# A change to a kernel

A Trainium2 kernel in raw Bass. Each change is traced through the code before it is run; then its result is given, and at the end why.

## The inputs

From the reference program:

~~~python
D_MODEL = 2048
BATCH = 1
SEQ = 128
DEPTH = 1
DEC_BATCH = 1
DEC_SEQ = 128
PAST_LEN = 128
GRID_W = 64
GLA_W = D_MODEL // 2
CONV_W = D_MODEL - GLA_W
GLA_HEADS = 4
DV_HEAD = GLA_W // GLA_HEADS
DK_HEAD = DV_HEAD // 2
GLA_DK = GLA_HEADS * DK_HEAD
GATE_RANK = 16
GATE_TAU = 16.0
CHUNK = 64
CONV_K = 31
N_EXPERTS = 16
N_GROUPS = 4
EXPERTS_PER_GROUP = N_EXPERTS // N_GROUPS
TOP_K = 2
MOE_FF = D_MODEL // 2
EXPERT_BLOCK = 128
DEEPNORM_ALPHA = (2 * DEPTH) ** 0.25
DEEPNORM_BETA = (8 * DEPTH) ** -0.25
EPS = 1e-5
V_START = 2 * GLA_DK
V_END = V_START + GLA_W
SPLIT_POINTS = (GLA_DK, 2 * GLA_DK, V_END, V_END + GLA_W, V_END + GLA_W + GATE_RANK, V_END + GLA_W + 2 * GATE_RANK)
IN_COLS = SPLIT_POINTS[-1] + 2 * CONV_W
kernel_name = 'hybrid_gla_conformer_moe_diffusion_step'
~~~

The reference program's inputs, by name, type and shape:

~~~text
x_prompt: float32 [1, 128, 2048]
x_sample: float32 [1, 128, 2048]
state_gla: float32 [1, 1, 2, 4, 128, 256]
c: float32 [1, 2048]
c_ctx: float32 [2048]
w_mod: float32 [1, 2048, 12288]
b_mod: float32 [1, 12288]
w_in: float32 [1, 2048, 5152]
w_gate_up: float32 [1, 2, 16, 512]
b_gate: float32 [1, 2, 512]
gla_norm_g: float32 [1, 1024]
w_dw: float32 [1, 31, 1024]
b_dw: float32 [1, 1024]
conv_ln_g: float32 [1, 1024]
conv_ln_b: float32 [1, 1024]
w_out: float32 [1, 2048, 2048]
ln1_g: float32 [1, 2048]
ln1_b: float32 [1, 2048]
ln2_g: float32 [1, 2048]
ln2_b: float32 [1, 2048]
w_router: float32 [2048, 16]
b_router: float32 [16]
w_e_gate: float32 [1, 16, 2048, 1024]
w_e_up: float32 [1, 16, 2048, 1024]
w_e_down: float32 [1, 16, 1024, 2048]
~~~

## The kernel

This version passes the check below. Parts that the changes do not touch are left out, as marked.

~~~python
from contextlib import ExitStack
import concourse.bass as bass
from concourse import mybir
ALU = mybir.AluOpType
ACT = mybir.ActivationFunctionType
F32 = mybir.dt.float32
I32 = mybir.dt.int32
U32 = mybir.dt.uint32
AX = mybir.AxisListType
P = 128
G = 2
D = 2048
KT = D // P
BANK = 512
NQ = D // BANK
HEADS, DK, DV = 4, 128, 256
HALF = 64
CAP = 128
BLK = 32
NBLK = CAP // BLK
GLA_W = CONV_W = 1024
CC = CONV_W // P
TAPS, PAD = 31, 15
RANK = 16
NE, NGRP, PER = 16, 4, 4
FF = 1024
FT = FF // P
EPS = 1e-5
ALPHA = 2.0 ** 0.25
TAU = 16.0
QSCALE = DK ** -0.5
SLOTS = 8
UNIT = 2048
SEG_UNITS = KT
PASS_UNITS = 8
PASSES_IN = 5
PASS_COL = (4128, 3104, 0, 1024, 2048)
Z_COL = 3072
GATE_BANKS = {1: (1, 2), 0: (2, 3)}
U_BANKS = (5, 6, 0, 5)
H2T_BANKS = (0, 1, 2, 7)
STEP_UNITS = 24
PRE_UNITS = 6 * SEG_UNITS + (PASSES_IN + 2) * PASS_UNITS
MAX_EXTRA = G * P * 2 // (CAP + 1)
NSTEP = NE + MAX_EXTRA
C_ID, C_INCF, C_RESTF, C_INCB, C_RESTB, C_BEFORE, C_ONES, C_IOTA, C_SEL = [P * i for i in range(9)]
C_SUM = C_SEL + 8 * P
C_KEY = C_SUM + 2
C_J = C_KEY + 32
C_EXP = C_J + 16 * MAX_EXTRA
C_OFF = C_EXP + NSTEP + 1
C_END = C_OFF + NSTEP + 1
def hybrid_step(nc, x_prompt, x_sample, state_gla, c, c_ctx, w_mod, b_mod, w_in, w_gate_up, b_gate,
# ... lines 54 to 56 left out
    with ExitStack() as ctx:
        def sb(name, shape, dt=F32):
            return ctx.enter_context(nc.sbuf_tensor(name, shape, dt))
        def sem(name):
            return ctx.enter_context(nc.semaphore(name))
        ps = [ctx.enter_context(nc.psum_tensor(f"bank{i}", [P, BANK], F32)) for i in range(8)]
        ring = sb("ring", [P, SLOTS, UNIT])
        xres = sb("xres", [P, G, D])
        hT = sb("hT", [P, KT, G * P])
        arena = sb("arena", [P, 5 * 2048])
        work = sb("work", [P, 10720])
        const = sb("const", [P, C_END])
        modrow = sb("modrow", [P, 4, BANK])
        lnrow = sb("lnrow", [P, 2, BANK])
        condT = sb("condT", [P, KT, 32])
        gcol = sb("gcol", [P, 3, CC])
# ... lines 73 to 78 left out
        small = sb("small", [P, 64])
        stats = sb("stats", [P, G, NQ, 6])
# ... lines 81 to 83 left out
        def part(t, at, *dims):
            n = 1
            for d in dims:
                n *= d
            v = t[:, at:at + n]
            if len(dims) == 2:
                return v.rearrange("p (a b) -> p a b", a=dims[0])
            if len(dims) == 3:
                return v.rearrange("p (a b c) -> p a b c", a=dims[0], b=dims[1])
            return v
        qk = part(arena, 0, G, 1024)
        vv = part(arena, 2048, G, 1024)
        rs = part(arena, 4096, G, 1024)
        uu = part(arena, 6144, G, 1024)
        convacc = part(arena, 6144, CC, G, P)
        gg = part(arena, 8192, G, 2, BANK)
        wz = part(arena, 0, KT, 32)
        zT = part(arena, 2048, 256)
        wgu = part(arena, 5120, 2, BANK)
        taprow = part(arena, 4096, 1024)
        posb = part(arena, 6144, D)
        rows = arena[0:88, 8192:8192 + P]
        h2 = part(arena, 0, G, D)
        acc = part(arena, 4096, G, D)
        g1b = part(arena, 4096, G, D)
# ... lines 109 to 119 left out
        UW = P + 2 * PAD
# ... lines 121 to 124 left out
        G2b = part(work, 0, G, D)
        B2b = part(work, 4096, G, D)
        XT = part(work, 0, KT, CAP)
# ... lines 128 to 135 left out
        ident = const[:, C_ID:C_ID + P]
        incl = [const[:, C_INCF:C_INCF + P], const[:, C_INCB:C_INCB + P]]
        rest = [const[:, C_RESTF:C_RESTF + P], const[:, C_RESTB:C_RESTB + P]]
        before = const[:, C_BEFORE:C_BEFORE + P]
        ones = const[:, C_ONES:C_ONES + P]
        iota = const[:, C_IOTA:C_IOTA + P]
        pick = lambda g, q: const[:, C_SEL + (2 * q + g) * P:C_SEL + (2 * q + g + 1) * P]
# ... lines 143 to 154 left out
            "xT_ps", "xT_evacuated", "modpart_evacuated", "modcol_ps", "bcol_ready", "modcol_ready",
            "h1_prompt", "h1_sample")]
        seg_out, seg_add, seg_dve = [sem(n) for n in ("seg_out", "seg_added", "seg_evacuated")]
        z_ps, z_ev, gate_ps, gate_out, gate_rdy = [sem(n) for n in (
            "z_ps", "z_evacuated", "gate_ps", "gate_out", "gate_ready")]
        ev = [sem(f"pass{i}_evacuated") for i in range(PASSES_IN)]
        uT_ps, uT_ev, conv_c, back_ps, back_var, back_ev = [sem(n) for n in (
            "uT_ps", "uT_evacuated", "conv_chain", "conv_back_ps", "conv_var", "conv_normed")]
        a_ps, a_exp, a_rdy, at_ps, at_ev, kv_ps, kv_ev, kv2_ps, o_ps, o_sq, o_rdy = [sem(n) for n in (
            "decays_ps", "decays_exp", "qk_decayed", "attn_ps", "attn_masked", "kv_ps", "state_mid", "kv2_ps",
            "o_ps", "o_rms", "o_ready")]
        fin_rdy, state_out = sem("final_state_ready"), sem("state_out")
        yT_ps, yT_ev, cT_ps, cT_ev = [sem(n) for n in ("yT_ps", "yT_evacuated", "cT_ps", "cT_evacuated")]
        bc_ps, bc_ev, row2 = [sem(n) for n in ("bcast_ps", "bcast_evacuated", "ln1_mod_rows")]
        m_ev, ln_v, ln_s, xn_rdy, h2_rdy, h2T_ps, h2T_v, h2T_s, lg_ps = [sem(n) for n in (
            "m_evacuated", "ln1_var", "ln1_sd", "x_normed", "h2_ready", "h2T_ps", "h2T_dve", "h2T_act", "logits_ps")]
        lmax, lexp, sel_rdy, rk_ps, tab_rdy = [sem(n) for n in (
            "logit_max", "logit_exp", "selected", "rank_ps", "steps_ready")]
        dch, ach = sem("dve_chain"), sem("act_chain")
        st_onehot, st_sel, st_gath, st_wTp, st_wN, st_wT, st_xv, st_xa = [sem(n) for n in (
# ... lines 175 to 183 left out
        def pass_bank(p, i):
            return (4 * p + i) % 7
        def pass_end(p):
            return 2 * SEG_UNITS + PASS_UNITS + 2 * PASS_UNITS * p - (1 if p else 0)
        def seg_slice(q):
            return slice(32 * q, 32 * q + 32)
        def for_steps(eng, expert, blocks):
            eng.wait_ge(tab_rdy, 1)
            with eng.Fori(0, NSTEP) as t:
                go = eng.value_load(steps[0:1, 3, bass.ds(t, 1)], min_val=0, max_val=1)
                with eng.If(go > 0):
                    nb = eng.value_load(steps[0:1, 1, bass.ds(t, 1)], min_val=1, max_val=NBLK)
                    b0 = eng.value_load(steps[0:1, 2, bass.ds(t, 1)], min_val=0, max_val=NBLK * NSTEP)
                    expert(t, b0)
                    for v in range(1, NBLK + 1):
                        with eng.If(nb == v):
                            blocks(t, b0, v)
# ... lines 201 to 204 left out
            def unit(dst, src):
                nonlocal n
                if n >= SLOTS:
                    sp.wait_ge(used, n - SLOTS + 1)
                sp.dma_start(dst, src).then_inc(slot[n % SLOTS], 16)
                n += 1
            def segment(s, kts=range(KT)):
                for kt in kts:
                    unit(ring[:, n % SLOTS, :], wmod2[kt * P:(kt + 1) * P, s * D:(s + 1) * D])
            def first_mod(qb):
                for s in range(2):
                    for u in range(4):
                        unit(ring[:, n % SLOTS, :].rearrange("p (i n) -> p i n", i=4),
                             wmod2[u * 512:(u + 1) * 512, s * D + qb * BANK:s * D + (qb + 1) * BANK]
                             .rearrange("(i p) n -> p i n", i=4))
            def wide_pass(w, col, us=range(PASS_UNITS), seg=None, kt0=0):
                for i, u in enumerate(us):
                    unit(ring[:, n % SLOTS, :].rearrange("p (i n) -> p i n", i=2),
                         w[u * 256:(u + 1) * 256, col:col + 1024].rearrange("(i p) n -> p i n", i=2))
                    if seg is not None:
                        segment(seg, [kt0 + i])
# ... lines 226 to 262 left out
            def gates(g):
                for d in range(2):
                    pool.wait_ge(gate_out, 4 * (1 - g) + 2 * d + 2)
                    nc.gpsimd.tensor_tensor(gg[:, g, d, :], gg[:, g, d, :], grelu[:, d, :], ALU.add).then_inc(gate_rdy, 1)
            def add_segment(s):
                pool.wait_ge(seg_out, s - 1)
                nc.gpsimd.tensor_tensor(modrow[:, s - 2, :], modrow[:, s - 2, :], segrow, ALU.add).then_inc(seg_add, 1)
# ... lines 270 to 286 left out
        def _(act):
            n = 0
            def link(ins):
                nonlocal n
                n += 1
                ins.then_inc(ach, 1)
                act.wait_ge(ach, n)
# ... lines 294 to 328 left out
            def evac(p, dst, func):
                act.wait_ge(used, pass_end(p))
                for g in range(G):
                    for hf in range(2):
                        nc.scalar.activation(dst[:, g, hf * BANK:(hf + 1) * BANK],
                                             ps[pass_bank(p, 2 * g + hf)][:, :], func).then_inc(ev[p], 1)
            evac(0, sig, ACT.Sigmoid)
            act.wait_ge(z_ps, 1)
            nc.scalar.copy(zT[0:32, :], ps[6][0:32, 0:256]).then_inc(z_ev, 1)
            def gates(g, banks):
                if g == 0:
                    act.wait_ge(gate_rdy, 2)
                for d in range(2):
                    dst = gg[:, g, d, :]
                    act.wait_ge(gate_ps, 2 * (1 - g) + d + 1)
                    nc.scalar.activation(grelu[:, d, :], ps[banks[d]][:, :], ACT.Relu, scale=-1.0).then_inc(gate_out, 1)
                    link(nc.scalar.activation(dst, ps[banks[d]][:, :], ACT.Abs))
                    link(nc.scalar.activation(dst, dst, ACT.Exp, scale=-1.0))
                    nc.scalar.activation(dst, dst, ACT.Ln, bias=ones[:, 0:1]).then_inc(gate_out, 1)
            def segment_out(s):
                act.wait_ge(used, pass_end(2 * s - 2) + 1)
                if s == 3:
                    act.wait_ge(seg_add, 1)
                nc.scalar.copy(segrow, ps[7][:, :]).then_inc(seg_out, 1)
            gates(1, GATE_BANKS[1])
            evac(2, qk, ACT.Copy)
            segment_out(2)
            gates(0, GATE_BANKS[0])
            evac(3, vv, ACT.Copy)
            evac(4, rs, ACT.Silu)
            segment_out(3)
            for gi, g in enumerate((1, 0)):
                if gi:
                    act.wait_ge(o_ps, 2)
                else:
                    act.wait_ge(gate_rdy, 4)
                    act.wait_ge(seg_add, 2)
                for d in range(2):
                    act.wait_ge(a_ps, 6 * gi + 1 + d)
                    nc.scalar.activation(qTt[:, d], ps[2 + d][:, :].rearrange("p (h t) -> p h t", h=HEADS),
                                         ACT.Exp).then_inc(a_exp, 1)
                    nc.scalar.activation(kTt[:, d], ps[2 + d][:, :].rearrange("p (h t) -> p h t", h=HEADS),
                                         ACT.Exp, scale=-1.0).then_inc(a_exp, 1)
                    act.wait_ge(a_ps, 6 * gi + 3 + d)
                    nc.scalar.activation(kdec[:, d, :], ps[4 + d][:, :], ACT.Exp).then_inc(a_exp, 1)
                if g == 0:
                    for i in range(4):
                        act.wait_ge(kv_ps, 4 + i + 1)
                        nc.scalar.copy(smid[:, i // 2, 2 * (i % 2):2 * (i % 2) + 2, :],
                                       ps[4 + i][:, :].rearrange("p (h v) -> p h v", h=2)).then_inc(kv_ev, 1)
                for h in range(HEADS):
                    act.wait_ge(o_ps, 2 * gi + h // 2 + 1)
                    link(nc.scalar.activation(junk[:, 0:DV], ps[2 + h // 2][:, (h % 2) * DV:(h % 2 + 1) * DV],
                                              ACT.Square, accum_out=small[:, 4 * g + h:4 * g + h + 1]))
                nc.scalar.activation(small[:, 16 + 4 * g:20 + 4 * g], small[:, 4 * g:4 * g + 4], ACT.Sqrt,
                                     bias=small[:, 63:64], scale=1.0 / DV).then_inc(o_sq, 1)
            act.wait_ge(fin_rdy, 8)
            act.dma_start(new_state[0, 0].rearrange("d h k v -> k d h v"), s0).then_inc(state_out, 16)
            act.wait_ge(back_var, 1)
            nc.scalar.activation(small[:, 32:34], small[:, 28:30], ACT.Sqrt, bias=small[:, 63:64]).then_inc(o_sq, 1)
            for i in range(G * CC):
                g, cc = divmod(i, CC)
                act.wait_ge(cT_ps, i // 4 + 1)
                nc.scalar.activation(hT[:, CC + cc, g * P:(g + 1) * P], ps[(6, 7, 0, 1)[i // 4]][:, (i % 4) * P:(i % 4 + 1) * P],
                                     ACT.Silu, bias=gcol[:, 2, cc:cc + 1], scale=gcol[:, 1, cc:cc + 1]).then_inc(cT_ev, 1)
            for i in range(24):
                dst = (g1b, G2b, B2b)[i // 8]
                g, q = divmod(i % 8, NQ)
                act.wait_ge(bc_ps, i + 1)
                if i == 8:
                    act.wait_ge(cT_ps, 4)
                    act.wait_ge(state_out, 16)
                nc.scalar.copy(dst[:, g, q * BANK:(q + 1) * BANK], ps[4 + i % 4][:, :]).then_inc(bc_ev, 1)
            for g in range(G):
                act.wait_ge(ln_v, g + 1)
                nc.scalar.activation(small[:, 40 + g:41 + g], small[:, 37 + 2 * g:38 + 2 * g], ACT.Sqrt,
                                     bias=small[:, 63:64]).then_inc(ln_s, 1)
                for b in range(2):
                    act.wait_ge(h2T_ps, 4 * g + 2 * b + 2)
                    nc.scalar.copy(hT[:, 4 * (2 * b + 1):4 * (2 * b + 2), g * P:(g + 1) * P],
                                   ps[H2T_BANKS[2 * b + 1]][:, :].rearrange("p (k t) -> p k t", k=4)).then_inc(h2T_s, 1)
            act.wait_ge(h2_rdy, 2)
            act.dma_start(lng, ln1_g[0].partition_broadcast(P)).then_inc(s_lnb, 16)
            act.dma_start(lnb, ln1_b[0].partition_broadcast(P)).then_inc(s_lnb, 16)
            act.wait_ge(lmax, 1)
            for g in range(G):
                nc.scalar.activation(rt[:, 1, g * NE:(g + 1) * NE], rt[:, 0, g * NE:(g + 1) * NE], ACT.Exp,
                                     bias=small[:, 44 + g:45 + g], accum_out=small[:, 48 + g:49 + g]).then_inc(lexp, 1)
            def expert(t, b0):
                for i in (1, 3):
                    act.wait_ge(st_gath, t * 4 + (i + 1))
                    nc.scalar.copy(XT[:, 4 * i:4 * i + 4, :],
                                   ps[i][:, :].rearrange("p (k s) -> p k s", k=4)).then_inc(st_xa, 1)
                act.wait_ge(st_wTp, t + 1)
                nc.scalar.copy(wselN, ps[4][:, 0:256].rearrange("p (g t) -> p g t", g=G)).then_inc(st_wN, 1)
            def blocks(t, b0, v):
                act.wait_ge(used, t * STEP_UNITS + (PRE_UNITS + 16))
# ... lines 426 to 453 left out
        def _(pe):
# ... lines 455 to 457 left out
            def arrive():
                pe.wait_ge(slot[n % SLOTS], 16 * (n // SLOTS + 1))
# ... lines 460 to 467 left out
            def seg_units(bank, kts):
                nonlocal n
                for kt in kts:
                    arrive()
                    for q in range(NQ):
                        last = mm(ps[bank][seg_slice(q), :], condT[:, kt, :],
                                  ring[:, n % SLOTS, q * BANK:(q + 1) * BANK], start=(kt == 0), stop=(kt == KT - 1))
                    last.then_inc(used, 1)
                    n += 1
            def first_mod(qb):
                nonlocal n
                for s in range(2):
                    if qb:
                        pe.wait_ge(part_ev, 2 * qb - 1 + s)
                    for u in range(4):
                        arrive()
                        for i in range(4):
                            last = mm(ps[4 + s][seg_slice(i), :], condT[:, 4 * u + i, :],
                                      ring[:, n % SLOTS, i * BANK:(i + 1) * BANK], start=(u == 0), stop=(u == 3))
                        last.then_inc(used, 1)
                        n += 1
            def mod_columns(qb):
                if qb:
                    pe.wait_ge(col_rdy, qb)
                for s in range(2):
                    pe.wait_ge(part_ev, 2 * qb + s + 1)
                    for j in range(NQ):
                        c0 = 8 * s + 2 * j
                        last = mm(ps[6][:, c0:c0 + 2], modpart[:, s, j * P:(j + 1) * P], const[:, C_SUM:C_SUM + 2],
                                  start=True, stop=True)
                last.then_inc(col_ps, 1)
            def wide_pass(bank, us=range(PASS_UNITS), before=None, after=None):
                nonlocal n
                for u in us:
                    arrive()
                    for i in range(2):
                        kt = 2 * u + i
                        for k in range(4):
                            if before and kt == 0:
                                before(k)
                            g, hf = divmod(k, 2)
                            last = mm(ps[bank[k]][:, :], hT[:, kt, g * P:(g + 1) * P],
                                      ring[:, n % SLOTS, i * 1024 + hf * BANK:i * 1024 + (hf + 1) * BANK],
                                      start=(kt == 0), stop=(kt == KT - 1))
                    last.then_inc(used, 1)
                    n += 1
                    if after:
                        after(u)
# ... lines 516 to 545 left out
            def gates(g, banks):
                for d in range(2):
                    mm(ps[banks[d]][:, :], zT[:, g * P:(g + 1) * P], wgu[:, d, :], start=True, stop=True).then_inc(gate_ps, 1)
            def u_transposed():
                pe.wait_ge(ev[1], 4)
                for i in range(G * CC):
                    g, cc = divmod(i, CC)
                    b = i // 4
                    if i == 12:
                        pe.wait_ge(uT_ev, 1)
                    last = tr(ps[U_BANKS[b]][:, (i % 4) * P:(i % 4 + 1) * P], uu[:, g, cc * P:(cc + 1) * P], ident)
                    if i % 4 == 3:
                        last.then_inc(uT_ps, 1)
            for p in range(1, PASSES_IN):
                def free_bank(k):
# ... lines 561 to 564 left out
                    if p >= 2 and k == 0:
                        pe.wait_ge(ev[p - 2], 4)
                    if p == 2 and k == 0:
                        pe.wait_ge(gate_out, 4)
                    if p == 3 and k == 0:
                        pe.wait_ge(uT_ev, 4)
                    if p == 4 and k == 0:
                        pe.wait_ge(gate_out, 8)
                    if k == 3:
                        pe.wait_ge(ev[p - 1], 1)
                def after(u):
                    s = 2 + (p - 1) // 2
# ... lines 577 to 581 left out
                    if p == 1 and u == 2:
                        pe.wait_ge(ev[0], 4)
                        pe.wait_ge(z_ev, 1)
                        pe.wait_ge(s_wgu, 48)
                        gates(1, GATE_BANKS[1])
                    if p == 2 and u == 1:
                        u_transposed()
                    if p == 3 and u == 1:
                        pe.wait_ge(ev[2], 4)
                        gates(0, GATE_BANKS[0])
                wide_pass([pass_bank(p, i) for i in range(4)], before=free_bank, after=after)
            def half_segment(k):
                seg_units(0, range(4 * k, 4 * k + 4))
            def decays(gi, g):
                if gi == 0:
                    pe.wait_ge(gate_rdy, 4)
                    pe.wait_ge(ev[4], 4)
                    pe.wait_ge(seg_out, 2)
                else:
                    pe.wait_ge(o_rdy, 4)
                    pe.wait_ge(kv_ev, 8)
                for d in range(2):
                    for h in range(HEADS):
                        last = mm(ps[2 + d][:, h * P:(h + 1) * P], gg[:, g, d, h * P:(h + 1) * P], incl[d],
                                  start=True, stop=True)
                    last.then_inc(a_ps, 1)
                for d in range(2):
                    mm(ps[4 + d][:, :], rest[d], gg[:, g, d, :], start=True, stop=True).then_inc(a_ps, 1)
                for i in range(2):
                    for h in range(HEADS):
                        last = tr(ps[6 + i][:, h * P:(h + 1) * P], qk[:, g, i * 512 + h * P:i * 512 + (h + 1) * P], ident)
                    last.then_inc(a_ps, 1)
            def kv(g, chunk, signal):
                for d in range(2):
                    r = slice(HALF * chunk[d], HALF * chunk[d] + HALF)
                    for h in range(HEADS):
                        last = mm(ps[4 + 2 * d + h // 2][:, (h % 2) * DV:(h % 2 + 1) * DV],
                                  kdec[r, d, h * P:(h + 1) * P], vv[r, g, h * DV:(h + 1) * DV], start=True, stop=True)
                        if h % 2:
                            last.then_inc(signal, 1)
            def scores(gi, g):
                pe.wait_ge(a_rdy, 8 * (gi + 1))
                for d in range(2):
                    for h in range(HEADS):
                        last = mm(ps[2 + d][:, h * P:(h + 1) * P], kTt[:, d, h, :], qTt[:, d, h, :],
                                  start=True, stop=True)
                    last.then_inc(at_ps, 1)
                kv(g, (0, 1), kv_ps)
            def outputs(gi, g):
                pe.wait_ge(at_ev, 2 * (gi + 1))
                pe.wait_ge(kv_ev, 8 if gi == 0 else 12)
                if g == 1:
                    pe.wait_ge(s_s0, 16)
                for h in range(HEADS):
                    o = ps[2 + h // 2][:, (h % 2) * DV:(h % 2 + 1) * DV]
                    v = vv[:, g, h * DV:(h + 1) * DV]
                    mm(o, attnT[:, 0, h, :], v, start=True, stop=False)
                    parts = [(0, 1, smid), (1, 0, smid)]
                    if g == 1:
                        parts += [(0, 0, s0), (1, 1, s0)]
                    mm(o, attnT[:, 1, h, :], v, start=False, stop=False)
                    for i, (d, ch, st) in enumerate(parts):
                        r = slice(HALF * ch, HALF * ch + HALF)
                        last = mm(o[r, :], qTt[:, d, h, r], st[:, d, h, :], start=False,
                                  stop=(i >= len(parts) - 2))
                    if h % 2:
                        last.then_inc(o_ps, 1)
            pe.wait_ge(ev[3], 4)
            half_segment(0)
            decays(0, 1)
            half_segment(1)
            scores(0, 1)
            half_segment(2)
            outputs(0, 1)
            half_segment(3)
            decays(1, 0)
            scores(1, 0)
            pe.wait_ge(kv_ev, 12)
            kv(0, (1, 0), kv2_ps)
            outputs(1, 0)
            pe.wait_ge(fin_rdy, 8)
            pe.wait_ge(conv_c, TAPS * CC)
            for i in range(G * CC):
                g, cc = divmod(i, CC)
                last = tr(ps[4 + i // 4][:, (i % 4) * P:(i % 4 + 1) * P], convacc[:, cc, g, :], ident)
                if i % 4 == 3:
                    last.then_inc(back_ps, 1)
            pe.wait_ge(o_rdy, 8)
            pe.wait_ge(back_ev, 2)
            for i in range(G * 8):
                g, kt = divmod(i, 8)
                last = tr(ps[2 + i // 4][:, (i % 4) * P:(i % 4 + 1) * P], vv[:, g, kt * P:(kt + 1) * P], ident)
                if i % 4 == 3:
                    last.then_inc(yT_ps, 1)
            pe.wait_ge(seg_dve, 1)
            for i in range(G * CC):
                g, cc = divmod(i, CC)
                last = tr(ps[(6, 7, 0, 1)[i // 4]][:, (i % 4) * P:(i % 4 + 1) * P], uu[:, g, cc * P:(cc + 1) * P], ident)
                if i % 4 == 3:
                    last.then_inc(cT_ps, 1)
            def broadcast(i, row, g, q):
                if i >= 4:
                    pe.wait_ge(bc_ev, i - 3)
                mm(ps[4 + i % 4][:, :], pick(g, q), row, start=True, stop=True).then_inc(bc_ps, 1)
            pe.wait_ge(yT_ev, 4)
            pe.wait_ge(cT_ev, G * CC)
            pe.wait_ge(seg_add, 1)
            for i in range(8):
                broadcast(i, modrow[:, 0, :], i // 4, i % 4)
            wide_pass([0, 1, 2, 3])
            pe.wait_ge(row2, 1)
            for i in range(16):
                row = (modrow[:, 2, :], modrow[:, 1, :])[i // 8]
                broadcast(8 + i, row, i % 8 // 4, i % 4)
            pe.wait_ge(bc_ev, 24)
            wide_pass([4, 5, 6, 7])
            pe.wait_ge(m_ev, 4)
            seg_units(3, range(0, 8))
            for g in range(G):
                pe.wait_ge(h2_rdy, g + 1)
                for b in range(4):
# ... lines 703 to 727 left out
            def unit_in(t, i):
                pe.wait_ge(slot[i % SLOTS], t * 48 + 16 * (PRE_UNITS // SLOTS + i // SLOTS + 1))
# ... lines 730 to 746 left out
            def combine(t, b0):
                pe.wait_ge(bk_yf, b0 * 64 + 64)
                pe.wait_ge(st_wT, t + 1)
                for j in range(8):
                    g, q = divmod(j, 4)
                    if g:
                        pe.wait_ge(st_add, t * 8 + (q + 9))
                    mm(ps[q][:, :], wselT[:, g, :], yf[:, q * BANK:(q + 1) * BANK], start=True, stop=True).then_inc(st_cmb, 1)
# ... lines 755 to 792 left out
        def _(dve):
            n = 0
            v = nc.vector
            def link(ins):
                nonlocal n
                n += 1
                ins.then_inc(dch, 1)
                dve.wait_ge(dch, n)
# ... lines 801 to 812 left out
            def parts_out(qb):
                if qb:
                    dve.wait_ge(col_ps, qb)
                for s in range(2):
                    dve.wait_ge(used, (10 * qb - 2 if qb else 0) + 4 * (s + 1))
                    v.tensor_copy(modpart[:, s, :], ps[4 + s][:, :]).then_inc(part_ev, 1)
# ... lines 819 to 841 left out
            for i in range(4):
                g, hf = divmod(i, 2)
                dve.wait_ge(ev[0], i + 1)
                cs = slice(hf * BANK, (hf + 1) * BANK)
                v.tensor_tensor(uu[:, g, cs], ps[pass_bank(1, i)][:, :], sig[:, g, cs], ALU.mult).then_inc(ev[1], 1)
            for i in range(4):
                g = i // 2
                dve.wait_ge(uT_ps, i + 1)
                v.tensor_copy(uT[:, 4 * (i % 2):4 * (i % 2) + 4, g, PAD:PAD + P],
                              ps[U_BANKS[i]][:, :].rearrange("p (c t) -> p c t", c=4)).then_inc(uT_ev, 1)
            dve.wait_ge(uT_ev, 4)
            done = 0
            for c0 in range(0, CC, 2):
                for k in range(TAPS):
                    for cc in (c0, c0 + 1):
# ... lines 857 to 860 left out
                        else:
                            dve.wait_ge(conv_c, done - 1)
                            last = v.scalar_tensor_tensor(convacc[:, cc], src, tapT[:, cc, k:k + 1], convacc[:, cc],
                                                          ALU.mult, ALU.add)
                        last.then_inc(conv_c, 1)
                        done += 1
            def gla(gi, g):
                for d in range(2):
                    dve.wait_ge(a_exp, 6 * gi + 3 * d + 1)
                    cols = (63, 127) if d == 0 else (0, 64)
                    for ch in range(2):
                        link(v.tensor_copy(decay[:, d, ch, :], qTt[:, d, :, cols[ch]]))
                    dve.wait_ge(a_ps, 6 * gi + 5)
                    v.scalar_tensor_tensor(qTt[:, d], ps[6][:, :].rearrange("p (h t) -> p h t", h=HEADS), QSCALE,
                                           qTt[:, d], ALU.mult, ALU.mult).then_inc(a_rdy, 1)
                    dve.wait_ge(a_exp, 6 * gi + 3 * d + 2)
                    dve.wait_ge(a_ps, 6 * gi + 6)
                    v.tensor_tensor(kTt[:, d], ps[7][:, :].rearrange("p (h t) -> p h t", h=HEADS), kTt[:, d],
                                    ALU.mult).then_inc(a_rdy, 1)
                    dve.wait_ge(a_exp, 6 * gi + 3 * d + 3)
                    v.tensor_tensor(kdec[:, d, :], qk[:, g, 512:1024], kdec[:, d, :], ALU.mult).then_inc(a_rdy, 2)
                for d in range(2):
                    dve.wait_ge(at_ps, 2 * gi + d + 1)
                    v.copy_predicated(attnT[:, d], incl[d].bitcast(U32).unsqueeze(1).broadcast_to([P, HEADS, P]),
                                      ps[2 + d][:, :].rearrange("p (h t) -> p h t", h=HEADS)).then_inc(at_ev, 1)
                if g == 1:
                    dve.wait_ge(s_s0, 16)
                    for i in range(8):
                        d, h = divmod(i, HEADS)
                        dve.wait_ge(kv_ps, i // 2 + 1)
                        v.scalar_tensor_tensor(smid[:, d, h, :], s0[:, d, h, :], decay[:, d, d, h:h + 1],
                                               ps[4 + i // 2][:, (i % 2) * DV:(i % 2 + 1) * DV],
                                               ALU.mult, ALU.add).then_inc(kv_ev, 1)
                else:
                    dve.wait_ge(kv_ev, 12)
                    for i in range(8):
                        d, h = divmod(i, HEADS)
                        dve.wait_ge(kv2_ps, i // 2 + 1)
                        v.scalar_tensor_tensor(s0[:, d, h, :], smid[:, d, h, :], decay[:, d, 1 - d, h:h + 1],
                                               ps[4 + i // 2][:, (i % 2) * DV:(i % 2 + 1) * DV],
                                               ALU.mult, ALU.add).then_inc(fin_rdy, 1)
                dve.wait_ge(o_sq, gi + 1)
                link(v.reciprocal(small[:, 20 + 4 * g:24 + 4 * g], small[:, 16 + 4 * g:20 + 4 * g]))
                for h in range(HEADS):
                    v.scalar_tensor_tensor(vv[:, g, h * DV:(h + 1) * DV], ps[2 + h // 2][:, (h % 2) * DV:(h % 2 + 1) * DV],
                                           small[:, 20 + 4 * g + h:21 + 4 * g + h], rs[:, g, h * DV:(h + 1) * DV],
                                           ALU.mult, ALU.mult).then_inc(o_rdy, 1)
            def segment_in(s, bank, units):
                dve.wait_ge(used, units)
                v.tensor_tensor(modrow[:, s - 2, :], ps[bank][:, :], modrow[:, s - 2, :], ALU.add).then_inc(seg_dve, 1)
            dve.wait_ge(ev[4], 4)
            gla(0, 1)
            dve.wait_ge(s_bmod, 32)
            segment_in(4, 0, pass_end(4) + 1 + SEG_UNITS)
            gla(1, 0)
            for i in range(4):
                g, b = divmod(i, 2)
                dve.wait_ge(back_ps, i + 1)
                link(v.bn_stats(stats[:, g, b, :], ps[4 + i][:, :]))
            for g in range(G):
                link(v.bn_aggr(small[:, 50 + 2 * g:52 + 2 * g], stats[:, g, 0:2, :]))
            v.tensor_copy(small[:, 28:30], small[:, 51:54:2]).then_inc(back_var, 1)
            dve.wait_ge(o_sq, 3)
            link(v.reciprocal(small[:, 34:36], small[:, 32:34]))
            for g in range(G):
                for b in range(2):
                    last = v.tensor_scalar(uu[:, g, b * BANK:(b + 1) * BANK], ps[4 + 2 * g + b][:, :],
                                           small[:, 50 + 2 * g:51 + 2 * g], small[:, 34 + g:35 + g],
                                           ALU.subtract, ALU.mult)
                last.then_inc(back_ev, 1)
            for i in range(4):
                g, b = divmod(i, 2)
                dve.wait_ge(yT_ps, i + 1)
                v.tensor_tensor(hT[:, 4 * b:4 * b + 4, g * P:(g + 1) * P],
                                ps[2 + i][:, :].rearrange("p (k t) -> p k t", k=4),
                                gcol[:, 0, 4 * b:4 * b + 4].unsqueeze(2).broadcast_to([P, 4, P]), ALU.mult).then_inc(yT_ev, 1)
            dve.wait_ge(s_ln, 64)
            dve.wait_ge(seg_dve, 1)
            dve.wait_ge(seg_add, 2)
            link(v.scalar_tensor_tensor(lnrow[:, 1, :], modrow[:, 2, :], 1.0, lnrow[:, 1, :], ALU.add, ALU.mult))
            link(v.scalar_tensor_tensor(modrow[:, 2, :], modrow[:, 2, :], 1.0, lnrow[:, 0, :], ALU.add, ALU.mult))
            v.tensor_tensor(modrow[:, 1, :], modrow[:, 1, :], lnrow[:, 1, :], ALU.add).then_inc(row2, 1)
            dve.wait_ge(bc_ev, 8)
            for p in range(2):
                dve.wait_ge(used, PRE_UNITS - SEG_UNITS + (p - 1) * PASS_UNITS)
                for g in range(G):
                    for hf in range(2):
                        q = 2 * p + hf
                        cs = slice(q * BANK, (q + 1) * BANK)
# ... lines 950 to 952 left out
                        link(v.scalar_tensor_tensor(xres[:, g, cs], xres[:, g, cs], ALPHA, g1b[:, g, cs], ALU.mult, ALU.add))
                        v.bn_stats(stats[:, g, q, :], xres[:, g, cs]).then_inc(dch, 1)
                        n += 1
            dve.wait_ge(dch, n)
            for g in range(G):
                v.bn_aggr(small[:, 36 + 2 * g:38 + 2 * g], stats[:, g, :, :]).then_inc(ln_v, 1)
            for g in range(G):
                dve.wait_ge(ln_s, g + 1)
                link(v.reciprocal(small[:, 42 + g:43 + g], small[:, 40 + g:41 + g]))
                if g == 0:
                    dve.wait_ge(bc_ev, 24)
                link(v.scalar_tensor_tensor(h2[:, g, :], xres[:, g, :], small[:, 36 + 2 * g:37 + 2 * g],
                                            G2b[:, g, :], ALU.subtract, ALU.mult))
                v.scalar_tensor_tensor(h2[:, g, :], h2[:, g, :], small[:, 42 + g:43 + g], B2b[:, g, :],
                                       ALU.mult, ALU.add).then_inc(h2_rdy, 1)
                for b in range(2):
                    dve.wait_ge(h2T_ps, 4 * g + 2 * b + 1)
                    v.tensor_copy(hT[:, 8 * b:8 * b + 4, g * P:(g + 1) * P],
                                  ps[H2T_BANKS[2 * b]][:, :].rearrange("p (k t) -> p k t", k=4)).then_inc(h2T_v, 1)
            for g in range(G):
                v.tensor_scalar(xres[:, g, :], xres[:, g, :], small[:, 36 + 2 * g:37 + 2 * g],
                                small[:, 42 + g:43 + g], ALU.subtract, ALU.mult).then_inc(xn_rdy, 1)
            v.memset(acc, 0.0).then_inc(st_add, 8)
            v.memset(wselT, 0.0).then_inc(st_wT, 1)
# ... lines 977 to 995 left out
            def best(src, mx, key, hot):
                link(v.tensor_reduce(mx, src, AX.X, ALU.max))
                link(v.tensor_tensor(key, src, b4(mx), ALU.is_equal))
                link(v.tensor_tensor(key, key, key4[:, 0:4 * mx.shape[1]].rearrange("p (a b) -> p a b", b=PER), ALU.mult))
                link(v.tensor_reduce(f8(3)[:, 0:mx.shape[1]], key, AX.X, ALU.max))
                link(v.tensor_tensor(hot, key, b4(f8(3)[:, 0:mx.shape[1]]), ALU.is_equal))
# ... lines 1002 to 1025 left out
            def block_count(dst, src, base):
                link(v.tensor_scalar(dst, src, base + BLK + 0.5, 1.0, ALU.is_gt, ALU.add))
                for k in range(2, NBLK):
                    link(v.scalar_tensor_tensor(dst, src, base + k * BLK + 0.5, dst, ALU.is_gt, ALU.add))
            def prefix(a, b, width):
                sh = 1
                while sh < width:
                    link(v.tensor_copy(rt[:, b, 0:sh], rt[:, a, 0:sh]))
                    link(v.tensor_tensor(rt[:, b, sh:width], rt[:, a, sh:width], rt[:, a, 0:width - sh], ALU.add))
                    a, b, sh = b, a, 2 * sh
                return a
# ... lines 1037 to 1064 left out
            def select(t, e):
                for g in range(G):
                    v.tensor_scalar(sel[:, g, :], iota, const[:, bass.ds(t + C_OFF, 1)],
                                    rt[:, 7, bass.ds(e + g * NE, 1)], ALU.add, ALU.is_equal).then_inc(st_onehot, 1)
                dve.wait_ge(st_onehot, t * 2 + 2)
                for g in range(G):
                    last = v.tensor_scalar(wsel[:, g, :], sel[:, g, :], rt[:, 5, bass.ds(e + g * NE, 1)], None, ALU.mult)
                last.then_inc(st_sel, 1)
            def expert(t, b0):
                for i in (0, 2):
                    dve.wait_ge(st_gath, t * 4 + (i + 1))
                    v.tensor_copy(XT[:, 4 * i:4 * i + 4, :],
                                  ps[i][:, :].rearrange("p (k s) -> p k s", k=4)).then_inc(st_xv, 1)
                dve.wait_ge(st_wTp, t + 1)
                nxt = dve.value_load(steps[0:1, 0, bass.ds(t + 1, 1)], min_val=0, max_val=NE - 1)
                select(t + 1, nxt)
            def blocks(t, b0, nb):
                for b in range(nb):
                    dve.wait_ge(bk_hs, b0 + (b + 1))
                    if b >= 2:
                        dve.wait_ge(bk_hTp, b0 + (b - 1))
                    v.tensor_tensor(hh[:, b % 2, :], hs[:, b % 2, :], ps[b][:, 256:512], ALU.mult).then_inc(bk_h, 1)
                    if b >= 1:
                        hT_out(b0, b - 1)
                hT_out(b0, nb - 1)
                add(t)
            def add(t):
                for j in range(8):
                    g, q = divmod(j, 4)
                    cs = slice(q * BANK, (q + 1) * BANK)
                    dve.wait_ge(st_cmb, t * 8 + (j + 1))
                    v.tensor_tensor(acc[:, g, cs], ps[q][:, :], acc[:, g, cs], ALU.add).then_inc(st_add, 1)
            def hT_out(b0, b):
                dve.wait_ge(bk_hTp, b0 + (b + 1))
                v.tensor_copy(hTm[:, b], ps[4 + b][:, 0:256].rearrange("p (j t) -> p j t", j=2)).then_inc(bk_hT, 1)
# ... lines 1100 to 1120 left out
_INS = ['x_prompt', 'x_sample', 'state_gla', 'c', 'c_ctx', 'w_mod', 'b_mod', 'w_in', 'w_gate_up', 'b_gate',
        'gla_norm_g', 'w_dw', 'b_dw', 'conv_ln_g', 'conv_ln_b', 'w_out', 'ln1_g', 'ln1_b', 'ln2_g', 'ln2_b',
        'w_router', 'b_router', 'w_e_gate', 'w_e_up', 'w_e_down']
_OUTS = [((1, 128, 2048), 'float32'), ((1, 128, 2048), 'float32'), ((1, 1, 2, 4, 128, 256), 'float32')]
def _constants():
# ... lines 1126 to 1141 left out
    t[:, C_KEY:C_KEY + 32] = np.tile([4, 3, 2, 1], 8)
# ... lines 1143 to 1152 left out
def kernel(**inputs):
# ... lines 1154 to 1160 left out
    for name, a in [(n, inputs[n]) for n in _INS] + [("table", table), ("pos", pos)]:
        a = _np.ascontiguousarray(a)
        arrays[f"in_{name}_dram"] = a
        args.append(nc.dram_tensor(f"in_{name}_dram", a.shape, _mybir.dt.from_np(a.dtype), kind="ExternalInput").ap())
    for i, (shape, dtype) in enumerate(_OUTS):
        dt = _mybir.dt.from_np(_np.dtype(dtype))
        args.append(nc.dram_tensor(f"out_{i}_dram", shape, dt, kind="ExternalOutput").ap())
# ... lines 1168 to 1171 left out
~~~

## The check

Each version is built for the chip and then run in the instruction-level simulator with its race detector on. The run must end, and the outputs must be finite and agree with the reference within bounds. A version can fail by a data race, a semaphore race, a deadlock, NaN or inf, wrong values, a read of memory that it has not written, or a refusal by the build. The simulator fills memory that was never written with NaN and refuses most reads of bytes that still belong to an earlier tile. The race detector takes semaphore waits and drains, with what follows from them, as order. Queue order serves between TensorE's matmuls and transposes, except in the row-tile case below; on another engine it does not order a compute instruction's write after an earlier compute instruction's read, whatever the distance. It also counts as data races, when nothing orders them, two engines on one PSUM bank and 32-partition quadrant, reads included; two matmuls from different row tiles of one tiling mode into one bank and quadrant; and two Pool instructions in which different Q7 cores both read or both write the same 16 partitions, the cores being counted from each operand's start partition. A wait on an engine's compute instruction covers its earlier compute instructions. Most reads of SBUF or PSUM bytes last written under another tensor's name are refused, padding included.

## Change 1, to the kernel above

~~~diff
--- before.py
+++ after.py
@@ -38,6 +38,7 @@
 Z_COL = 3072
 GATE_BANKS = {1: (1, 2), 0: (2, 3)}
 U_BANKS = (5, 6, 0, 5)
+BACK_BANKS = ((6, 0), (1, 6))
 H2T_BANKS = (0, 1, 2, 7)
 STEP_UNITS = 24
 PRE_UNITS = 6 * SEG_UNITS + (PASSES_IN + 2) * PASS_UNITS
@@ -96,6 +97,7 @@
         rs = part(arena, 4096, G, 1024)
         uu = part(arena, 6144, G, 1024)
         convacc = part(arena, 6144, CC, G, P)
+        cn = part(work, 4096, G, 1024)
         gg = part(arena, 8192, G, 2, BANK)
         wz = part(arena, 0, KT, 32)
         zT = part(arena, 2048, 256)
@@ -158,14 +160,14 @@
         z_ps, z_ev, gate_ps, gate_out, gate_rdy = [sem(n) for n in (
             "z_ps", "z_evacuated", "gate_ps", "gate_out", "gate_ready")]
         ev = [sem(f"pass{i}_evacuated") for i in range(PASSES_IN)]
-        uT_ps, uT_ev, conv_c, back_ps, back_var, back_ev = [sem(n) for n in (
-            "uT_ps", "uT_evacuated", "conv_chain", "conv_back_ps", "conv_var", "conv_normed")]
+        uT_ps, uT_ev, conv_c, back_ps, back_var, back_sd, back_ev = [sem(n) for n in (
+            "uT_ps", "uT_evacuated", "conv_chain", "conv_back_ps", "conv_var", "conv_sd", "conv_normed")]
         a_ps, a_exp, a_rdy, at_ps, at_ev, kv_ps, kv_ev, kv2_ps, o_ps, o_sq, o_rdy = [sem(n) for n in (
             "decays_ps", "decays_exp", "qk_decayed", "attn_ps", "attn_masked", "kv_ps", "state_mid", "kv2_ps",
             "o_ps", "o_rms", "o_ready")]
         fin_rdy, state_out = sem("final_state_ready"), sem("state_out")
         yT_ps, yT_ev, cT_ps, cT_ev = [sem(n) for n in ("yT_ps", "yT_evacuated", "cT_ps", "cT_evacuated")]
-        bc_ps, bc_ev, row2 = [sem(n) for n in ("bcast_ps", "bcast_evacuated", "ln1_mod_rows")]
+        bc_in, row2 = [sem(n) for n in ("rows_broadcast", "ln1_mod_rows")]
         m_ev, ln_v, ln_s, xn_rdy, h2_rdy, h2T_ps, h2T_v, h2T_s, lg_ps = [sem(n) for n in (
             "m_evacuated", "ln1_var", "ln1_sd", "x_normed", "h2_ready", "h2T_ps", "h2T_dve", "h2T_act", "logits_ps")]
         lmax, lexp, sel_rdy, rk_ps, tab_rdy = [sem(n) for n in (
@@ -355,6 +357,10 @@
             segment_out(2)
             gates(0, GATE_BANKS[0])
             evac(3, vv, ACT.Copy)
+            for g in range(G):
+                act.wait_ge(back_var, g + 1)
+                nc.scalar.activation(small[:, 32 + g:33 + g], small[:, 51 + 2 * g:52 + 2 * g], ACT.Sqrt,
+                                     bias=small[:, 63:64]).then_inc(back_sd, 1)
             evac(4, rs, ACT.Silu)
             segment_out(3)
             for gi, g in enumerate((1, 0)):
@@ -371,6 +377,12 @@
                                          ACT.Exp, scale=-1.0).then_inc(a_exp, 1)
                     act.wait_ge(a_ps, 6 * gi + 3 + d)
                     nc.scalar.activation(kdec[:, d, :], ps[4 + d][:, :], ACT.Exp).then_inc(a_exp, 1)
+                if g == 1:
+                    for i in range(G * CC):
+                        cg, cc = divmod(i, CC)
+                        act.wait_ge(cT_ps, i // 4 + 1)
+                        nc.scalar.activation(hT[:, CC + cc, cg * P:(cg + 1) * P], ps[1][:, (i % 4) * P:(i % 4 + 1) * P],
+                                             ACT.Silu, bias=gcol[:, 2, cc:cc + 1], scale=gcol[:, 1, cc:cc + 1]).then_inc(cT_ev, 1)
                 if g == 0:
                     for i in range(4):
                         act.wait_ge(kv_ps, 4 + i + 1)
@@ -384,21 +396,20 @@
                                      bias=small[:, 63:64], scale=1.0 / DV).then_inc(o_sq, 1)
             act.wait_ge(fin_rdy, 8)
             act.dma_start(new_state[0, 0].rearrange("d h k v -> k d h v"), s0).then_inc(state_out, 16)
-            act.wait_ge(back_var, 1)
-            nc.scalar.activation(small[:, 32:34], small[:, 28:30], ACT.Sqrt, bias=small[:, 63:64]).then_inc(o_sq, 1)
-            for i in range(G * CC):
-                g, cc = divmod(i, CC)
-                act.wait_ge(cT_ps, i // 4 + 1)
-                nc.scalar.activation(hT[:, CC + cc, g * P:(g + 1) * P], ps[(6, 7, 0, 1)[i // 4]][:, (i % 4) * P:(i % 4 + 1) * P],
-                                     ACT.Silu, bias=gcol[:, 2, cc:cc + 1], scale=gcol[:, 1, cc:cc + 1]).then_inc(cT_ev, 1)
-            for i in range(24):
-                dst = (g1b, G2b, B2b)[i // 8]
-                g, q = divmod(i % 8, NQ)
-                act.wait_ge(bc_ps, i + 1)
-                if i == 8:
-                    act.wait_ge(cT_ps, 4)
-                    act.wait_ge(state_out, 16)
-                nc.scalar.copy(dst[:, g, q * BANK:(q + 1) * BANK], ps[4 + i % 4][:, :]).then_inc(bc_ev, 1)
+            def broadcast(dst, place):
+                for g in range(G):
+                    for q in range(NQ):
+                        r = 32 * q + g
+                        act.dma_start(dst[:, g, q * BANK:(q + 1) * BANK],
+                                      modrow[r:r + 1, place, :].partition_broadcast(P)).then_inc(bc_in, 16)
+            act.wait_ge(o_rdy, 8)
+            act.wait_ge(cT_ps, 4)
+            act.wait_ge(seg_add, 1)
+            broadcast(g1b, 0)
+            act.wait_ge(row2, 1)
+            act.wait_ge(state_out, 16)
+            broadcast(G2b, 2)
+            broadcast(B2b, 1)
             for g in range(G):
                 act.wait_ge(ln_v, g + 1)
                 nc.scalar.activation(small[:, 40 + g:41 + g], small[:, 37 + 2 * g:38 + 2 * g], ACT.Sqrt,
@@ -586,6 +597,16 @@
                         gates(1, GATE_BANKS[1])
                     if p == 2 and u == 1:
                         u_transposed()
+                    if p == 4 and u in (1, 4):
+                        g = (u - 1) // 3
+                        if g == 0:
+                            pe.wait_ge(ev[3], 4)
+                            pe.wait_ge(conv_c, TAPS * CC)
+                        else:
+                            pe.wait_ge(back_ev, 1)
+                        for cc in range(CC):
+                            last = tr(ps[BACK_BANKS[g][cc // 4]][:, (cc % 4) * P:(cc % 4 + 1) * P], convacc[:, cc, g, :], ident)
+                        last.then_inc(back_ps, 1)
                     if p == 3 and u == 1:
                         pe.wait_ge(ev[2], 4)
                         gates(0, GATE_BANKS[0])
@@ -646,11 +667,23 @@
                                   stop=(i >= len(parts) - 2))
                     if h % 2:
                         last.then_inc(o_ps, 1)
-            pe.wait_ge(ev[3], 4)
+            def conv_transposed(i):
+                g = i // 2
+                if i:
+                    pe.wait_ge(cT_ev, 4 * i)
+                for k in range(4):
+                    cc = 4 * (i % 2) + k
+                    last = tr(ps[1][:, k * P:(k + 1) * P], cn[:, g, cc * P:(cc + 1) * P], ident)
+                last.then_inc(cT_ps, 1)
+            pe.wait_ge(back_ev, 2)
+            decays(0, 1)
+            conv_transposed(0)
             half_segment(0)
-            decays(0, 1)
+            conv_transposed(1)
             half_segment(1)
+            conv_transposed(2)
             scores(0, 1)
+            conv_transposed(3)
             half_segment(2)
             outputs(0, 1)
             half_segment(3)
@@ -659,41 +692,15 @@
             pe.wait_ge(kv_ev, 12)
             kv(0, (1, 0), kv2_ps)
             outputs(1, 0)
+            pe.wait_ge(o_rdy, 8)
             pe.wait_ge(fin_rdy, 8)
-            pe.wait_ge(conv_c, TAPS * CC)
-            for i in range(G * CC):
-                g, cc = divmod(i, CC)
-                last = tr(ps[4 + i // 4][:, (i % 4) * P:(i % 4 + 1) * P], convacc[:, cc, g, :], ident)
-                if i % 4 == 3:
-                    last.then_inc(back_ps, 1)
-            pe.wait_ge(o_rdy, 8)
-            pe.wait_ge(back_ev, 2)
             for i in range(G * 8):
                 g, kt = divmod(i, 8)
                 last = tr(ps[2 + i // 4][:, (i % 4) * P:(i % 4 + 1) * P], vv[:, g, kt * P:(kt + 1) * P], ident)
                 if i % 4 == 3:
                     last.then_inc(yT_ps, 1)
-            pe.wait_ge(seg_dve, 1)
-            for i in range(G * CC):
-                g, cc = divmod(i, CC)
-                last = tr(ps[(6, 7, 0, 1)[i // 4]][:, (i % 4) * P:(i % 4 + 1) * P], uu[:, g, cc * P:(cc + 1) * P], ident)
-                if i % 4 == 3:
-                    last.then_inc(cT_ps, 1)
-            def broadcast(i, row, g, q):
-                if i >= 4:
-                    pe.wait_ge(bc_ev, i - 3)
-                mm(ps[4 + i % 4][:, :], pick(g, q), row, start=True, stop=True).then_inc(bc_ps, 1)
             pe.wait_ge(yT_ev, 4)
-            pe.wait_ge(cT_ev, G * CC)
-            pe.wait_ge(seg_add, 1)
-            for i in range(8):
-                broadcast(i, modrow[:, 0, :], i // 4, i % 4)
             wide_pass([0, 1, 2, 3])
-            pe.wait_ge(row2, 1)
-            for i in range(16):
-                row = (modrow[:, 2, :], modrow[:, 1, :])[i // 8]
-                broadcast(8 + i, row, i % 8 // 4, i % 4)
-            pe.wait_ge(bc_ev, 24)
             wide_pass([4, 5, 6, 7])
             pe.wait_ge(m_ev, 4)
             seg_units(3, range(0, 8))
@@ -864,6 +871,18 @@
                                                           ALU.mult, ALU.add)
                         last.then_inc(conv_c, 1)
                         done += 1
+            for g in range(G):
+                dve.wait_ge(back_ps, g + 1)
+                for b in range(2):
+                    link(v.bn_stats(stats[:, g, b, :], ps[BACK_BANKS[g][b]][:, :]))
+                v.bn_aggr(small[:, 50 + 2 * g:52 + 2 * g], stats[:, g, 0:2, :]).then_inc(back_var, 1)
+                dve.wait_ge(back_sd, g + 1)
+                link(v.reciprocal(small[:, 34 + g:35 + g], small[:, 32 + g:33 + g]))
+                for b in range(2):
+                    last = v.tensor_scalar(cn[:, g, b * BANK:(b + 1) * BANK], ps[BACK_BANKS[g][b]][:, :],
+                                           small[:, 50 + 2 * g:51 + 2 * g], small[:, 34 + g:35 + g],
+                                           ALU.subtract, ALU.mult)
+                last.then_inc(back_ev, 1)
             def gla(gi, g):
                 for d in range(2):
                     dve.wait_ge(a_exp, 6 * gi + 3 * d + 1)
@@ -885,6 +904,7 @@
                                       ps[2 + d][:, :].rearrange("p (h t) -> p h t", h=HEADS)).then_inc(at_ev, 1)
                 if g == 1:
                     dve.wait_ge(s_s0, 16)
+                    dve.wait_ge(cT_ps, 4)
                     for i in range(8):
                         d, h = divmod(i, HEADS)
                         dve.wait_ge(kv_ps, i // 2 + 1)
@@ -915,21 +935,6 @@
             gla(1, 0)
             for i in range(4):
                 g, b = divmod(i, 2)
-                dve.wait_ge(back_ps, i + 1)
-                link(v.bn_stats(stats[:, g, b, :], ps[4 + i][:, :]))
-            for g in range(G):
-                link(v.bn_aggr(small[:, 50 + 2 * g:52 + 2 * g], stats[:, g, 0:2, :]))
-            v.tensor_copy(small[:, 28:30], small[:, 51:54:2]).then_inc(back_var, 1)
-            dve.wait_ge(o_sq, 3)
-            link(v.reciprocal(small[:, 34:36], small[:, 32:34]))
-            for g in range(G):
-                for b in range(2):
-                    last = v.tensor_scalar(uu[:, g, b * BANK:(b + 1) * BANK], ps[4 + 2 * g + b][:, :],
-                                           small[:, 50 + 2 * g:51 + 2 * g], small[:, 34 + g:35 + g],
-                                           ALU.subtract, ALU.mult)
-                last.then_inc(back_ev, 1)
-            for i in range(4):
-                g, b = divmod(i, 2)
                 dve.wait_ge(yT_ps, i + 1)
                 v.tensor_tensor(hT[:, 4 * b:4 * b + 4, g * P:(g + 1) * P],
                                 ps[2 + i][:, :].rearrange("p (k t) -> p k t", k=4),
@@ -940,7 +945,7 @@
             link(v.scalar_tensor_tensor(lnrow[:, 1, :], modrow[:, 2, :], 1.0, lnrow[:, 1, :], ALU.add, ALU.mult))
             link(v.scalar_tensor_tensor(modrow[:, 2, :], modrow[:, 2, :], 1.0, lnrow[:, 0, :], ALU.add, ALU.mult))
             v.tensor_tensor(modrow[:, 1, :], modrow[:, 1, :], lnrow[:, 1, :], ALU.add).then_inc(row2, 1)
-            dve.wait_ge(bc_ev, 8)
+            dve.wait_ge(bc_in, 128)
             for p in range(2):
                 dve.wait_ge(used, PRE_UNITS - SEG_UNITS + (p - 1) * PASS_UNITS)
                 for g in range(G):
@@ -960,7 +965,7 @@
                 dve.wait_ge(ln_s, g + 1)
                 link(v.reciprocal(small[:, 42 + g:43 + g], small[:, 40 + g:41 + g]))
                 if g == 0:
-                    dve.wait_ge(bc_ev, 24)
+                    dve.wait_ge(bc_in, 384)
                 link(v.scalar_tensor_tensor(h2[:, g, :], xres[:, g, :], small[:, 36 + 2 * g:37 + 2 * g],
                                             G2b[:, g, :], ALU.subtract, ALU.mult))
                 v.scalar_tensor_tensor(h2[:, g, :], h2[:, g, :], small[:, 42 + g:43 + g], B2b[:, g, :],
~~~

### Trace

**1. The hunks, in order.**
- `BACK_BANKS = ((6, 0), (1, 6))` is new.
- `cn` is new: work columns 4096 to 6143.
- Semaphores: `back_sd` added; `bc_ps` and `bc_ev` replaced by `bc_in`.
- ACT: two Sqrts on `small[:, 51+2g]` between `evac(3)` and `evac(4)`; conv SiLU moved into the g==1 turn, reading bank 1; the 24 PSUM copies replaced by 24 DMAs from `modrow`.
- PE: convacc transposes in pass 4 after units 1 and 4; `conv_transposed` on bank 1; the old conv, cT and broadcast blocks removed, with waits on `seg_dve`, `cT_ev` 16, `seg_add`, `row2` and `bc_ev`.
- DVE: conv LayerNorm moved before `gla`; `cT_ps` 4 wait before smid; waits become `bc_in` 128 and 384.

**2. Are pass-4 banks clear of BACK_BANKS?** `pass_bank(4, i)` is (16+i)%7 = 2, 3, 4, 5. Pass 3 used 5, 6, 0, 1. The u==1 hook has `pe.wait_ge(ev[3], 4)`, so ACT has read 6, 0 and 1. For g=1, bank 6 is reused after `pe.wait_ge(back_ev, 1)`, which follows both DVE reads of 6 and 0. Each bank takes four 128-column transposes, 512 fp32. Closed.

**3. Is there a cycle around the new ACT waits?** ACT needs `back_var` 1, hence `back_ps` 1 from PE at pass 4, unit 1. That pass needs `ev[2]` 4, `gate_out` 8 and `ev[3]` 1, all issued by ACT earlier. At unit 4 PE needs `back_ev` 1, which needs `back_sd` 1, available after `back_var` 1. Then `back_ps` 2, `back_var` 2, `back_sd` 2, and `evac(4)` at `used` 103. The convolution needs only `uT_ev` 4 and its own chain. No cycle.

**4. Same-engine hazards in the DVE LayerNorm.** The bn_stats are linked. bn_aggr is not linked, but DVE waits `back_sd`, which ACT raises after `back_var`, so columns 50 to 53 are complete. The reciprocal is linked. stats is later rewritten after that same chain. Sqrt and reciprocal columns are 32, 33 and 34, 35. Closed.

**5. cn in work.** The work views are partly left out, so not all the old owners of 4096 to 6143 are visible. DVE waits `cT_ps` 4 before the smid writes, which covers PE's reads of cn if the two share bytes. The cn write follows `back_ps`, hence `conv_c` complete, so uT reads are done. cn is written before PE's reads: `pe.wait_ge(back_ev, 2)`. Nothing printed is against it.

**6. Bank 1 in conv_transposed.** Trip 0 is ordered by `back_ev` 2. Trip 1 waits `cT_ev` 4, trip 2 waits 8, trip 3 waits 12. ACT reads element i after `cT_ps` i//4+1, so reads 0 to 3 finish before trip 1 writes. ACT reaches these reads after `a_ps` 4, and `decays(0, 1)` gives six increments before trip 0. scores needs `a_rdy` 8 from DVE, which needs the six `a_exp`, issued by ACT before the SiLU loop. No hang.

**7. Was the removed `pe.wait_ge(cT_ev, G * CC)` needed?** wide_pass reads `hT[:, 8:16]`, last written at `cT_ev` 16, while PE waits directly only for 12. ACT's SiLUs precede its `o_sq` increments; DVE waits `o_sq`, then gives `o_rdy`; PE has `pe.wait_ge(o_rdy, 8)`. A wait on an engine's compute instruction covers its earlier compute instructions, so this closes. Bank 1's last reads close the same way.

**8. Removed `seg_dve` wait for bank 0.** `segment_in(4, 0, ...)` precedes `gla(1, 0)` on DVE, and `o_rdy` 8 comes from that gla. PE has both before wide_pass. Banks 2 to 5 close by `yT_ev` 4; 6 and 7 by `fin_rdy` 8.

**9. g1b destination.** g1b is arena 4096 to 8191, over rs and uu/convacc. ACT waits `o_rdy` 8 (rs read) and `cT_ps` 4 (convacc transposes earlier on PE). Source `modrow[:, 0, :]` is complete at `seg_add` 1. G2b and B2b wait `row2` 1 and `state_out` 16, which covers s0's read; `o_rdy` 8 covers attention's reads. Source rows are r = 32q+g: 0, 32, 64, 96, then 1, 33, 65, 97, matching the strips of `seg_slice`. The exact pick matrix lies in `_constants`, left out.

**10. Are the DMA operands legal?** Source and destination are fp32 in SBUF, issued from ACT. The source repeats one row with step 0; the Trainium skill's DMA page allows a source to repeat. `modrow[r:r+1, place, :]` keeps a length-one dim, while the kernel's printed `partition_broadcast(P)` is on a 1-D DRAM row. Whether the builder accepts this shape cannot be settled from the lines; it remains a smaller risk.

**11. The counting of bc_in.** All 24 DMAs do `.then_inc(bc_in, 16)` on one semaphore: 8 for g1b (128), 8 for G2b (256), 8 for B2b (384). DVE does `dve.wait_ge(bc_in, 128)` and then reads `g1b[:, g, cs]` into xres. Can an increment from a G2b DMA meet that wait? That depends on whether G2b issue waits for g1b to land.
- ACT after `broadcast(g1b, 0)`: `act.wait_ge(row2, 1)`, `act.wait_ge(state_out, 16)`, then `broadcast(G2b, 2)`.
- row2 is raised by DVE just before its `bc_in` wait, and depends on `s_ln`, `seg_dve` and `seg_add`, none on `bc_in`.
- state_out concerns the state store, issued before.
- No ACT wait on `bc_in` exists.

So G2b and B2b DMAs can be in flight while g1b's are. The Trainium skill's page "DMA: Bandwidth & Descriptors" says completion is not FIFO per issuing engine, and that two DMAs in flight sharing a semaphore can pass a wait early because the later one's engine increments fill the count. Example: seven g1b DMAs complete (112), the eighth at 15, and one engine of the first G2b DMA adds 1: 128 is reached with part of `g1b[:, 1, 1536:2048]` not landed.

**12. Did the old form have this?** There `bc_ev` was raised by ACT copies, from one engine in order, so `bc_ev` 8 named exactly the g1b copies. The new wait on 384 is sound, since it needs every increment; only the partial 128 is ambiguous. Nothing earlier on DVE orders the g1b read otherwise.

**13. Weighing.** Banks, the LayerNorm move and removed waits close. The ambiguous wait at 128 exists in the ordering graph, whatever timing the simulator has. The same defect leaves the g1b read unordered, but it arises at the wait, so a semaphore race is the forecast first failure. The data race is the second reading, and a refusal of the broadcast shape the third.

Verdict before the run: it fails with a semaphore race (chance of passing: 15 in 100).

### Result

The version was refused by the build.

~~~text
AssertionError: AP partition dimension must have nonzero step
  line 1173, in kernel: hybrid_step(nc, *args)
  line 288, in hybrid_step: @block.scalar
  line 408, in _: broadcast(g1b, 0)
  line 403, in broadcast: act.dma_start(dst[:, g, q * BANK:(q + 1) * BANK],
~~~

## Trying a fix

The build stops at line 403, first reached from `broadcast(g1b, 0)` at line 408: a partition dimension has step zero. Step 10 left this shape open. `modrow[r:r+1, place, :].partition_broadcast(P)` puts the step 0, count 128 in dim 0, where an SBUF operand has its partitions; `ln1_g[0].partition_broadcast(P)` is in DRAM, where dim 0 is only an address step. The three `broadcast` calls share the slip. The repair must give the repeated read a DRAM source: a small DRAM tensor takes rows 32q and 32q+1, a full-count wait follows, and each row is then broadcast. This keeps broadcasting by DMA and off PE. Step 11's partial count on `bc_in` is mended too: `g1b` gets its own semaphore.

~~~diff
--- before.py
+++ after.py
@@ -168,5 +168,6 @@
         fin_rdy, state_out = sem("final_state_ready"), sem("state_out")
         yT_ps, yT_ev, cT_ps, cT_ev = [sem(n) for n in ("yT_ps", "yT_evacuated", "cT_ps", "cT_evacuated")]
-        bc_in, row2 = [sem(n) for n in ("rows_broadcast", "ln1_mod_rows")]
+        mrow_out, g1b_in, gb_in, row2 = [sem(n) for n in ("mod_rows_out", "g1_broadcast", "ln1_broadcast", "ln1_mod_rows")]
+        mrows = nc.dram_tensor("mod_rows_dram", [3, G, D], F32, kind="Internal").ap()
         m_ev, ln_v, ln_s, xn_rdy, h2_rdy, h2T_ps, h2T_v, h2T_s, lg_ps = [sem(n) for n in (
             "m_evacuated", "ln1_var", "ln1_sd", "x_normed", "h2_ready", "h2T_ps", "h2T_dve", "h2T_act", "logits_ps")]
@@ -397,18 +398,24 @@
             act.wait_ge(fin_rdy, 8)
             act.dma_start(new_state[0, 0].rearrange("d h k v -> k d h v"), s0).then_inc(state_out, 16)
-            def broadcast(dst, place):
+            def rows_out(place):
+                for q in range(NQ):
+                    act.dma_start(mrows[place, :, q * BANK:(q + 1) * BANK],
+                                  modrow[32 * q:32 * q + G, place, :]).then_inc(mrow_out, 16)
+            def broadcast(dst, place, done):
                 for g in range(G):
-                    for q in range(NQ):
-                        r = 32 * q + g
-                        act.dma_start(dst[:, g, q * BANK:(q + 1) * BANK],
-                                      modrow[r:r + 1, place, :].partition_broadcast(P)).then_inc(bc_in, 16)
+                    act.dma_start(dst[:, g, :], mrows[place, g].partition_broadcast(P)).then_inc(done, 16)
             act.wait_ge(o_rdy, 8)
             act.wait_ge(cT_ps, 4)
             act.wait_ge(seg_add, 1)
-            broadcast(g1b, 0)
+            rows_out(0)
+            act.wait_ge(mrow_out, 16 * NQ)
+            broadcast(g1b, 0, g1b_in)
             act.wait_ge(row2, 1)
+            rows_out(2)
+            rows_out(1)
+            act.wait_ge(mrow_out, 48 * NQ)
             act.wait_ge(state_out, 16)
-            broadcast(G2b, 2)
-            broadcast(B2b, 1)
+            broadcast(G2b, 2, gb_in)
+            broadcast(B2b, 1, gb_in)
             for g in range(G):
                 act.wait_ge(ln_v, g + 1)
@@ -946,5 +953,5 @@
             link(v.scalar_tensor_tensor(modrow[:, 2, :], modrow[:, 2, :], 1.0, lnrow[:, 0, :], ALU.add, ALU.mult))
             v.tensor_tensor(modrow[:, 1, :], modrow[:, 1, :], lnrow[:, 1, :], ALU.add).then_inc(row2, 1)
-            dve.wait_ge(bc_in, 128)
+            dve.wait_ge(g1b_in, 16 * G)
             for p in range(2):
                 dve.wait_ge(used, PRE_UNITS - SEG_UNITS + (p - 1) * PASS_UNITS)
@@ -966,5 +973,5 @@
                 link(v.reciprocal(small[:, 42 + g:43 + g], small[:, 40 + g:41 + g]))
                 if g == 0:
-                    dve.wait_ge(bc_in, 384)
+                    dve.wait_ge(gb_in, 32 * G)
                 link(v.scalar_tensor_tensor(h2[:, g, :], xres[:, g, :], small[:, 36 + 2 * g:37 + 2 * g],
                                             G2b[:, g, :], ALU.subtract, ALU.mult))
~~~

No SBUF operand now has a zero partition step. The stores count 64, then 192, each awaited in full before the dependent loads; `g1b_in` reaches 32 and `gb_in` 64 with no uncounted increment. ACT waits on nothing that needs those loads, so no cycle appears. The risks are the `Internal` kind of `dram_tensor`, two more semaphores, a row order in `pick` other than 32q+g, and an overlap of `cn` in the left-out work views. These leave a pass more likely than not. Chance of passing: 72 in 100.

The patched version passed the check.

The run confirms that the build accepts the DRAM source and that the outputs agree; nothing was run on a chip. The patch cures the fault for the check. It gives up the direct SBUF copy: each load waits for its stores. `rows_out(0)` could stand before the `o_rdy` wait. The separate `g1b_in` was not tested alone. "The repair must give the repeated read a DRAM source" is too strong: the matmul broadcast of the printed kernel also avoids the refused operand, though it puts the work back on PE. "ACT waits on nothing that needs those loads" is false: its later `ln_v` wait does, but the loads are issued before it.

## Why change 1 failed

The rule that decides the case is the builder's: dim 0 of an SBUF access pattern is the partition dimension and must have a nonzero step. The skill's DMA page agrees on which dimension is meant: on the SBUF side the DGE takes the partition from dim 0 only. Before the change no broadcast DMA printed had an SBUF source; these rows went out by matmul and ACT copy.

For step 11's count, an increment that a wait does not count is safe only when it is ordered after the wait or after the increments counted. The G2b DMAs had neither order against the wait for 128.

On a chip. The build refuses this version, so no program exists and nothing reaches a chip.

The trace in hindsight. Step 10 went wrong. It quoted the right operand but closed the zero step with "allows a source to repeat". That sentence permits repeated elements; it does not say that an SBUF pattern may repeat along its partition dimension. The step then worried about the "length-one dim", which is not what the message names, and called refusal "a smaller risk"; step 13 ranked it third. The declaration `modrow = sb("modrow", [P, 4, BANK])`, set beside the DRAM sources `ln1_g[0]` and `ln1_b[0]`, showed that the precedent did not carry over.

Step 13 ranked a run-time semaphore fault above a builder check, although a refused operand is met before anything runs. The ambiguity of steps 11 and 12 agrees with the skill's warning about DMAs in flight on one semaphore, but no run reached it. The patched version does not have it: g1b signals `g1b_in`, while G2b and B2b signal `gb_in`.

To carry over. When a `partition_broadcast`, or any other pattern with a step of 0, is applied to an SBUF operand, write out dim 0 of the resulting pattern: a step of 0 there is refused, while the same broadcast from a DRAM copy of the row was accepted here.
